# A change to a kernel

A Trainium2 kernel in raw Bass. Each change is traced through the code before it is run; then its result is given, and at the end why.

## The inputs

From the reference program:

~~~python
D_MODEL = 1024
BATCH = 1
SEQ = 256
DEPTH = 2
GRID_W = 64
CTX_LEN = 256
N_MIXERS = 3
N_MOD = 9
FFN_DIM = 2816
EPS = 1e-6
HYENA_ORDER = 2
HYENA_SHORT_K = 3
HYENA_EMB = 33
HYENA_BANDS = (HYENA_EMB - 1) // 2
HYENA_FILTER_HIDDEN = 64
HYENA_FAST_DECAY = 0.3
HYENA_SLOW_DECAY = 1.5
HYENA_DECAY_TARGET = 1e-2
SSM_INNER = 2 * D_MODEL
SSM_HEAD_DIM = 64
SSM_HEADS = SSM_INNER // SSM_HEAD_DIM
SSM_GROUPS = 8
HEADS_PER_GROUP = SSM_HEADS // SSM_GROUPS
SSM_STATE = 128
SSM_CONV_K = 3
SSM_CHUNK = 128
SSM_BC_DIM = SSM_GROUPS * SSM_STATE
SSM_CONV_DIM = SSM_INNER + 2 * SSM_BC_DIM
SSM_IN_DIM = SSM_INNER + SSM_CONV_DIM + 2 * SSM_HEADS
MLA_HEADS = 16
MLA_NOPE = 64
MLA_ROPE = 32
MLA_V = 64
MLA_Q_RANK = 768
MLA_KV_RANK = 256
MLA_QK = MLA_NOPE + MLA_ROPE
MLA_SCALE = MLA_QK ** -0.5
MLA_DOWN = MLA_Q_RANK + MLA_KV_RANK + MLA_ROPE
ROPE_AXIS = MLA_ROPE // 2
ROPE_BASE = 10000.0
Q_BLOCK = 128
N_HYENA = (DEPTH + N_MIXERS - 1) // N_MIXERS
N_MLA = DEPTH // N_MIXERS
~~~

The reference program's inputs, by name, type and shape:

~~~text
x: float32 [1, 256, 1024]
c: float32 [1, 1024]
ctx: float32 [1, 256, 1024]
c_ctx: float32 [1024]
ada_w: float32 [2, 1024, 9216]
ada_b: float32 [2, 9216]
ffn_in: float32 [2, 2, 1024, 5632]
ffn_out: float32 [2, 2, 2816, 1024]
hy_in_w: float32 [1, 1024, 3072]
hy_in_b: float32 [1, 3072]
hy_conv_w: float32 [1, 3, 3072]
hy_conv_b: float32 [1, 3072]
hy_pos_w1: float32 [1, 33, 64]
hy_pos_b1: float32 [1, 64]
hy_freq: float32 [1, 64]
hy_pos_w2: float32 [1, 64, 64]
hy_pos_b2: float32 [1, 64]
hy_pos_w3: float32 [1, 64, 4096]
hy_bias: float32 [1, 2, 1024]
hy_out_w: float32 [1, 1024, 1024]
hy_out_b: float32 [1, 1024]
mb_in_w: float32 [1, 1024, 6208]
mb_conv_w: float32 [1, 3, 4096]
mb_conv_b: float32 [1, 4096]
mb_dt_bias: float32 [1, 2, 32]
mb_A_log: float32 [1, 2, 32]
mb_D: float32 [1, 32]
mb_norm_w: float32 [1, 2048]
mb_out_w: float32 [1, 2048, 1024]
mla_w_down: float32 [0, 1024, 1056]
mla_q_norm: float32 [0, 768]
mla_w_uq: float32 [0, 768, 1536]
mla_kv_norm: float32 [0, 256]
mla_w_ukv: float32 [0, 256, 2048]
mla_w_o: float32 [0, 1024, 1024]
final_norm_w: float32 [1024]
~~~

## The kernel

This version passes the check below. Parts that the changes do not touch are left out, as marked.

~~~python
from contextlib import ExitStack, contextmanager
import concourse.bass as bass
from concourse import mybir
F32 = mybir.dt.float32
F32R = mybir.dt.float32r
ALU = mybir.AluOpType
ACT = mybir.ActivationFunctionType
AX = mybir.AxisListType
P = 128
D = 1024
DT = D // P
L = 256
NT = 2 * L
# ... lines 14 to 32 left out
class Ada:
    def __init__(self, plan, loads):
        self.load = plan["load"]
        plan["load"] += loads
        self.end = plan["load"]
def ada_place(tile):
    m = tile + FIRST_M
    return m // MODT, m % MODT
V_ADA = 0
# ... lines 42 to 56 stand in the diff
PI_DOWN = 3.1415925
class Chain:
    def __init__(self, eng, sem):
        self.eng, self.sem, self.base, self.n = eng, sem, 0, 0
    def mark(self, ins):
        ins.then_inc(self.sem, 1)
        self.n += 1
    def sync(self):
        self.eng.wait_ge(self.sem, self.base + self.n)
    def __call__(self, ins):
        self.mark(ins)
# ... lines 68 to 86 left out
        self.w, self.raw, self.q, self.h = plan["w"], plan["w"], plan["q"], plan["h"]
        self.gate, self.conv, self.zf, self.norm = plan["gate"], plan["conv"], plan["zf"], plan["norm"]
        for name, add in (("w", w), ("q", q), ("h", h), ("gate", gate),
                          ("conv", conv), ("zf", zf), ("norm", norm)):
            plan[name] += add
def build(nc, t, out, kscr, afscr, cscr):
    plan = dict(w=0, q=0, h=0, gate=1, conv=3, zf=3, norm=0)
    P0 = Place(plan, q=16, h=DT)
    ffn_in, ffn_out, norms = {}, {}, {}
# ... lines 96 to 101 left out
        ffn_in[key] = Place(plan, w=FT, q=FT, gate=FT)
        ffn_out[key] = Place(plan, w=2 * DT, h=DT)
# ... lines 104 to 110 left out
    HYDFT = Place(plan, w=2)
# ... lines 112 to 125 left out
    with ExitStack() as ctx:
        top = [16512]
        def at(name, shape, dt, offset):
            return nc.alloc_sbuf_tensor_at(name, shape, dt, offset=offset)
# ... lines 130 to 139 left out
        def sem(name):
            return ctx.enter_context(nc.semaphore(name))
        KB = 1024
# ... lines 143 to 151 left out
        big = room(88 * KB)
# ... lines 153 to 155 left out
        hyu = at("hyu", [P, 24, NT], F32, big + 40 * KB)
        kst = [at(f"kst{i}", [P, 5, 512], F32, big + 10 * i * KB) for i in range(2)]
        dft = at("dft", [P, 1280], F32, big + 20 * KB)
# ... lines 159 to 166 left out
        decay = at("decay", [P, 2, D], F32, big + 56 * KB)
# ... lines 168 to 179 left out
        raw = [sb(f"raw{i}", [CW]) for i in range(2)]
# ... lines 181 to 185 left out
        prod = [at(f"prod{i}", [P, 4, 512], F32, o_w + (8 + 16 * i) * KB) for i in range(2)]
        assert HYDFT.w % 2 == 0
        o = [o_w]
        def core(name, cols, parts=P):
# ... lines 190 to 199 left out
        mask = core("mask", [3, P])
        btok = at("btok", [P, 2, D], F32, o_w)
        tt = [sb(f"tt{i}", [NT]) for i in range(4)]
        o_tt = o_w + 32 * KB
        dts = at("dts", [P, 8, L], F32, o_tt)
        cb0 = at("cb0", [P, D], F32, o_tt + 4 * KB)
        pp = [sb(f"pp{i}", [NT]) for i in range(2)]
        csx = tt[0:2] + pp + [at(f"csx{i}", [P, 2 * L], F32, o_raw + (MBOUT.w + 1) % 2 * 8 * KB + 2 * i * KB)
# ... lines 208 to 214 stand in the diff
        ada_rawf = [at(f"ada_rawf{i}", [P, D], F32, big + (40 + 44 * i) * KB) for i in range(2)]
        ada_rawo = [at(f"ada_rawo{i}", [P, D], F32, o_xl + 4 * i * KB) for i in range(2)]
        ada_rawx = [at(f"ada_rawx{i}", [P, D], F32, big + (56 + 4 * i) * KB) for i in range(2)]
        ada_rawh = [at(f"ada_rawh{i}", [P, D], F32, big + 4 * i * KB) for i in range(2)]
# ... lines 219 to 221 left out
        vecs = sb("vecs", [V_ALL])
        mods = [sb(f"mods{i}", [MODT, 2]) for i in range(2)]
        small = sb("small", [129])
# ... lines 225 to 230 left out
        ident = small[:, 0:P]
        mask0 = small[:, P:P + 1]
        banks = [ctx.enter_context(nc.psum_tensor(f"banks{i}", [P, 2, 512], F32)) for i in range(4)]
        bank = [banks[i // 2][:, i % 2, :] for i in range(8)]
        raw_in = [sem(f"raw_in{i}") for i in range(2)]
# ... lines 236 to 245 left out
        s_dft = sem("s_dft")
# ... lines 247 to 253 left out
        p_ready = sem("p_ready")
# ... lines 255 to 269 left out
        dve_own = sem("dve_own")
# ... lines 271 to 292 left out
        y_hi = sem("y_hi")
        y_lo = sem("y_lo")
        vt_t = sem("vt_t")
# ... lines 296 to 303 stand in the diff
        cv_silu = sem("cv_silu")
        dt_v = sem("dt_v")
        dt_e = sem("dt_e")
# ... lines 307 to 357 left out
        def _(sp):
            def load(r, src, k, n):
                slot = r % 2
                dst = raw[slot][:, 0:k * n].rearrange("p (k n) -> p k n", n=n)
                sp.dma_start(dst, src).then_inc(raw_in[slot], 16)
# ... lines 363 to 376 left out
            def c_load(which, dst):
                sp.dma_start(dst[:], cscr[which].partition_broadcast(P)).then_inc(cb_in, 16)
            def ada_stream(pl, count, src, k, n, ada_pl, loads, pieces, every, bases):
                begin(pl)
                for j in range(count):
# ... lines 382 to 386 left out
                    if j == 1:
                        if pl.w:
                            sp.wait_ge(w_used, pl.w)
                        else:
                            sp.wait_ge(fil_mm, 16)
                            sp.wait_ge(p_ready, 16)
# ... lines 393 to 400 left out
            def ffn_out_src(view):
                return lambda m, half: view[:, half * 11:half * 11 + 11, ds(m * P, P)]
            def ffn_stream(key, view_in, view_out):
# ... lines 404 to 408 left out
                ada_stream(ffn_in[key], FT, ffn_in_src(view_in), 8, 256, ada_in_ffn[key], IN_LOADS, ada_rawf, 2, bases_in)
                ada_stream(ffn_out[key], 2 * DT, ffn_out_src(view_out), 11, P, ada_out_ffn[key], OUT_LOADS, ada_rawo, 2,
                           lambda: c_load(1, cb1o))
            def ffn_out_stream(pl, view):
                stream(pl, 2 * DT, ffn_out_src(view), 11, P)
            sp.dma_start(small[:], t["c_small"]).then_inc(s_cst, 16)
            for d in range(2):
# ... lines 416 to 422 stand in the diff
                    sp.dma_start(hT[:], rows(t["x_t"])).then_inc(s_x, 16)
                sp.dma_start(ada_k[k][:], t["ada_first"][k * P:k * P + P, :]).then_inc(k_in[k], 16)
            def one_base(key):
                sp.wait_ge(rms_bc, norms[key].norm + 1)
                c_load(1, cb1)
# ... lines 428 to 435 stand in the diff
                    sp.wait_ge(raw_in[1], 16 * ((HYDFT.raw + 1) // 2 + 1))
                if j >= 2:
                    sp.wait_ge(w_lo, HYOUT.w - 1 + j)
                load(HYOUT.raw + j, hyo_v[:, :, j * 256:j * 256 + 256], 8, 256)
# ... lines 440 to 443 left out
            load(DTP.raw, mbi_v[:, :, MB_IN - P:MB_IN], 8, P)
            for j in range(4):
                sp.wait_ge(w_lo, CP.w - 1 + j)
                load(CP.raw + j, mbi_v[:, :, INNER + 3072 + j * 256:INNER + 3328 + j * 256], 8, 256)
            for j in range(8):
                sp.wait_ge(w_lo, ZP.w - 1 + j)
                load(ZP.raw + j, mbi_v[:, :, j * 256:j * 256 + 256], 8, 256)
# ... lines 451 to 480 left out
        def _(act):
            def split_hi(n, cols, r_slot, r_uses, w_free):
                act.wait_ge(raw_in[r_slot], r_uses * 16)
                if w_free is not None and w_free > 0:
                    act.wait_ge(w_used, w_free)
                return act.activation(wh[n % 2][:, 0:cols], raw[r_slot][:, 0:cols], ACT.Copy).then_inc(w_hi, 1)
# ... lines 487 to 490 left out
            def hi_tile(q, uses, dst, src=None):
                act.wait_ge(p_ready, uses)
                act.activation(dst, src if src is not None else pp[q % 2][:, :], ACT.Copy).then_inc(p_hi, 1)
# ... lines 494 to 499 left out
            def norm_hi(key, layer, k0, n, w):
# ... lines 501 to 503 left out
                for k in range(DT):
                    act.wait_ge(p_ready, pl.q + k + 1)
# ... lines 506 to 514 left out
            def ffn(key, layer, k0, ada, after, n=NT):
                pi, po = ffn_in[key], ffn_out[key]
# ... lines 517 to 522 left out
                def pair(i, last):
                    act.wait_ge(w_used, i * 2 + (pi.w + 1))
                    act.wait_ge(p_ready, i * 2 + pi.q)
                    if n == L:
                        for u in range(2):
                            act.activation(tt[2 + u][:, 0:n], bank[u][:, n:2 * n], ACT.Copy).then_inc(half_in, 1)
# ... lines 529 to 535 left out
                        act.wait_ge(w_used, i * 2 + (pi.w + 2))
                        for u in range(2):
                            act.activation(acc[:, u * n:u * n + n], bank[2 + u][:, n:2 * n], ACT.Copy).then_inc(half_in, 1)
# ... lines 539 to 552 left out
                act.wait_ge(p_ready, pi.q + FT)
# ... lines 554 to 580 left out
            act.dma_start(vecs[:], t["vec_cols"]).then_inc(s_vec, 16)
# ... lines 582 to 589 left out
            act.activation(rs[:, 17:18], eps[:], ACT.Copy).then_inc(z_free, 3)
            act.activation(rs[:, 18:19], eps[:], ACT.Copy).then_inc(cv_silu, 2)
# ... lines 592 to 594 left out
            act.wait_ge(s_dft, 32)
            act.activation(dfh[:], dft[:], ACT.Copy).then_inc(dft_hi, 1)
# ... lines 597 to 652 left out
            def turned_hi(conv, j0, j1):
                for j in range(j0, j1):
                    act.wait_ge(vt_t, conv * 8 + j + 1)
                    act.activation(xh[:, TURN[j], :], bank[turn_bank(conv, j)][:], ACT.Copy).then_inc(vt_hi, 1)
            def hy_in_pair(i, last):
                for u in range(2):
                    if i == 2 and u == 0:
                        act.dma_start(par[64:128, 0:1], t["mb_dt_bias"][0].rearrange("d (h o) -> (d h) o", o=1)).then_inc(s_par, 16)
                        act.dma_start(par[64:128, 1:2], t["mb_A_log"][0].rearrange("d (h o) -> (d h) o", o=1)).then_inc(s_par, 16)
# ... lines 662 to 665 left out
                    if last and u == 1:
                        act.wait_ge(ada_av, 2 * ADA_HY.end)
                        act.dma_start(ksb[:], kscr).then_inc(spec_ld, 16)
                        act.wait_ge(raw_in[HYDFT.raw % 2], 16 * (HYDFT.raw // 2 + 1))
                        act.wait_ge(w_used, HYDFT.w - 1)
                        act.activation(wh[0][:, 0:1024], raw[0][:, 0:1024], ACT.Copy).then_inc(w_hi, 2)
# ... lines 672 to 674 left out
                    if last and u == 1:
                        turned_hi(0, 0, 2)
                    for s in range(2):
                        m = 2 * HY_ORDER[2 * i + u] + s
                        act.wait_ge(hy_ready, i * 4 + u * 2 + s + 1)
                        act.activation(tt[s][:], bank[2 * u + s][:], ACT.Identity,
# ... lines 681 to 692 stand in the diff
                if j:
                    split_hi(HYOUT.w + j, CW, r % 2, r // 2 + 1, HYOUT.w + j - 1)
                if j:
# ... lines 696 to 699 left out
            pl = ffn_in["01"]
            split_hi(pl.w, CW, pl.raw % 2, pl.raw // 2 + 1, pl.w - 1)
            ffn("01", 0, 6, True, ffn_in["10"])
# ... lines 703 to 705 left out
            def conv_chunk(pl, j, split, dst, n, t0):
                u, first = j % 2, pl.conv - 3
                act.wait_ge(w_used, pl.w + j + 1)
                for s in range(2):
                    m = j * 2 + s
                    act.wait_ge(cv_silu, first + m + 1)
                    act.activation(tt[t0 + s][:, 0:n], bank[2 * u + s][:, 0:n], ACT.Identity,
                                   bias=vecs[:, V_MB_CB + first + m:V_MB_CB + first + m + 1],
                                   scale=vecs[:, V_MB_CW + CONVT + first + m:V_MB_CW + CONVT + first + m + 1]).then_inc(cv_in, 1)
# ... lines 715 to 751 left out
            for b in range(4):
                act.wait_ge(tb_mm, b + 1)
                if b == 0:
                    act.dma_start(mask[:].rearrange("p a n -> p (a n)"), t["c_mask"]).then_inc(s_mask, 16)
                act.activation(btok[:, b // 2, (b % 2) * 512:(b % 2) * 512 + 512], bank[6 + b % 2][:],
                               ACT.Copy).then_inc(tb_out, 1)
            for g in range(GROUPS):
                act.wait_ge(st_mm, g + 1)
                act.activation(ssb[:, :, g * 256:g * 256 + 256], bank[4 + g % 2][:].rearrange("p (a n) -> p a n", a=2),
                               ACT.Copy).then_inc(st_out, 1)
# ... lines 762 to 768 left out
            def d_x(g):
                act.wait_ge(tr_mm, 8 + 2 * (g // 2) + 2)
                for m in (2 * g, 2 * g + 1):
                    act.activation(xb[:, 0, m, :], xb[:, 0, m, :], ACT.Copy, scale=dcol[:, m:m + 1]).then_inc(dx_done, 1)
# ... lines 773 to 790 left out
            act.wait_ge(raw_in[MBOUT.raw % 2], 16 * (MBOUT.raw // 2 + 1))
            act.activation(mwh[:], raw[MBOUT.raw % 2][:], ACT.Copy).then_inc(w_hi, 1)
# ... lines 793 to 799 left out
            for g in range(GROUPS):
                act.wait_ge(p_ready, MBN.q + g + 1)
                act.activation(ynh[:, 2 * g:2 * g + 2, :].rearrange("p a n -> p (a n)"), ppn[g % 4][:],
                               ACT.Copy).then_inc(p_hi, 1)
# ... lines 804 to 815 left out
        def _(dve):
            own = Chain(dve, dve_own)
            def split_lo(n_slot, count, cols, r_slot):
                dve.wait_ge(w_hi, count)
                dve.tensor_tensor(wl[n_slot][:, 0:cols], raw[r_slot][:, 0:cols],
                                  wh[n_slot][:, 0:cols].bitcast(F32), ALU.subtract).then_inc(w_lo, 1)
            def next_lo(pl, i, u, per, cols=CW):
                split_lo((pl.w + u + 1) % 2, i * per + (pl.w + u + 2), cols, (pl.raw + u + 1) % 2)
            def ada_weigh(n, pieces, c_ctx, bases, free=3):
                if bases:
                    dve.wait_ge(cb_in, 16 * bases)
                for i in range(2):
                    layer, m = ada_place(2 * n + i)
                    dve.wait_ge(ada_in[i], 16 * (n + 1))
                    half = 0.5 if m // DT in (2, 8) else 1.0
# ... lines 831 to 848 left out
            def norm(key, layer, k0, w, n=NT):
# ... lines 850 to 857 left out
                def second_lo():
                    dve.wait_ge(w_hi, w.w + 2)
                    dve.tensor_tensor(wl[second][:], raw[(w.raw + 1) % 2][:], wh[second][:].bitcast(F32),
                                      ALU.subtract).then_inc(w_lo, 1)
                def scaled(k):
                    if key in SCALED:
                        dve.wait_ge(xs_done, SCALED[key] * DT + k + 1)
                        dve.tensor_tensor(xt[:, k, :], xs[:, k, :], bank[7][:], ALU.mult).then_inc(p_ready, 1)
                        return
                    for g in range(n // L):
                        tok = slice(g * L, g * L + L)
                        ins = dve.scalar_tensor_tensor(xt[:, k, tok], hT[:, k, tok], m[:, DT * (k0 + 1) + k, g:g + 1],
                                                       bank[7][:, tok], ALU.mult, ALU.mult)
                    ins.then_inc(p_ready, 1)
                def low(k):
                    dve.wait_ge(p_hi, pl.q + k + 1)
                    for g in range(n // L):
                        tok = slice(g * L, g * L + L)
# ... lines 876 to 892 left out
            def ffn(key, layer, k0, ada, after, n=NT):
                norm(key, layer, k0, ffn_in[key], n)
                pi, po = ffn_in[key], ffn_out[key]
                def gate_lo(i):
                    for u in range(2):
                        dve.wait_ge(p_hi, i * 2 + (pi.q + u + 1))
                        dve.tensor_tensor(gl[:, i * 2 + u, 0:n], pp[(pi.q + u) % 2][:, 0:n],
                                          gh[:, i * 2 + u, 0:n].bitcast(F32), ALU.subtract).then_inc(p_lo, 1)
                def pair(i, last):
# ... lines 902 to 909 left out
                    if n == L:
                        dve.wait_ge(w_used, i * 2 + (pi.w + 1))
                        for u in range(2):
                            dve.wait_ge(half_in, i * 4 + u + 1)
                            dve.tensor_tensor(tt[2 + u][:, 0:n], tt[2 + u][:, 0:n], bank[u][:, 0:n], ALU.add).then_inc(half_sum, 1)
# ... lines 915 to 918 left out
                    dve.wait_ge(w_used, i * 2 + (pi.w + 2))
# ... lines 920 to 925 left out
                    for u in range(2):
                        dve.wait_ge(gate_ready, i * 2 + (pi.gate + u + 1))
                        pp_free(i * 2 + (pi.q + u))
                        dve.tensor_tensor(pp[(pi.q + u) % 2][:, 0:n], tt[u][:, 0:n],
                                          acc[:, u * n:u * n + n] if n == L else bank[2 + u][:, 0:n],
                                          ALU.mult).then_inc(p_ready, 1)
# ... lines 932 to 948 left out
            def take_mods():
# ... lines 950 to 952 left out
                dve.tensor_tensor(mods[0][:, 0:2 * DT, :].rearrange("p (g s) c -> p s g c", s=4),
                                  bank[7][:].rearrange("p (s g c) -> p s g c", s=4, g=4)[:, :, :, 0:2],
                                  vecs[:, V_ADA:V_ADA + 2 * DT].rearrange("p (g s) -> p s g", s=4).unsqueeze(3)
                                  .to_broadcast([P, 4, 4, 2]), ALU.add).then_inc(mods_out, 1)
# ... lines 957 to 968 left out
            def hidden(layer):
# ... lines 970 to 977 left out
                for part in TWO_PI:
                    own(dve.scalar_tensor_tensor(arg, cyc, -part, arg, ALU.mult, ALU.add))
# ... lines 980 to 984 left out
            for layer in range(2):
                rows_ = vecs[:, V_ADA + MODT * layer:V_ADA + MODT * layer + MODT].rearrange("p (i k) -> p i k", k=DT)
                own.mark(dve.tensor_scalar(rows_[:, 1:9:3, :], rows_[:, 1:9:3, :], 1.0, None, ALU.add))
                own.mark(dve.tensor_scalar(rows_[:, 2:9:6, :], rows_[:, 2:9:6, :], 0.5, None, ALU.mult))
# ... lines 989 to 991 left out
            dve.tensor_scalar(hsm[:, 2, :], hsm[:, 4, :], rs[:, 22:23], None, ALU.mult).then_inc(hid_odd, 1)
            def filter_tap(q):
                unit, n = q // 4, q % 4 // 2
# ... lines 995 to 1002 stand in the diff
                if unit > 1 and j == 0:
                    dve.wait_ge(spec_mm, 5 * (unit - 1))
                dve.tensor_tensor(fel[unit % 2][:, j % 2, j // 2, :], tapv[q % 4][:],
                                  feh[unit % 2][:, j % 2, j // 2, :].bitcast(F32), ALU.subtract).then_inc(p_lo, 1)
            dve.wait_ge(s_w3, 48)
            for q0, q1 in ((0, 8), (8, 12), (12, 16)):
                for q in range(q0, q1):
                    filter_tap(q)
                    if q == 1:
                        dve.wait_ge(dft_hi, 1)
                        dve.tensor_tensor(dfl[:], dft[:], dfh[:].bitcast(F32), ALU.subtract).then_inc(dft_lo, 1)
# ... lines 1014 to 1018 left out
            open_lo(ffn_in["00"])
# ... lines 1020 to 1023 left out
            def turned_lo(conv, j0, j1):
                for j in range(j0, j1):
                    b = TURN[j]
                    dve.wait_ge(vt_hi, conv * 8 + j + 1)
                    dve.tensor_tensor(xl[:, b, :], bank[turn_bank(conv, j)][:], xh[:, b, :].bitcast(F32),
                                      ALU.subtract).then_inc(vt_lo, 1)
            def hy_in_pair(i, last):
                for u in range(2):
                    if last and u == 1:
                        dve.wait_ge(w_hi, HYDFT.w + 2)
                        dve.tensor_tensor(wl[0][:, 0:1024], raw[0][:, 0:1024], wh[0][:, 0:1024].bitcast(F32),
                                          ALU.subtract).then_inc(w_lo, 2)
# ... lines 1036 to 1041 left out
                    for s in range(2):
                        m = 2 * HY_ORDER[2 * i + u] + s
                        src = tt[s][:].rearrange("p (a n) -> p a n", a=2)
                        dst = hyu[:, m, :].rearrange("p (a n) -> p a n", a=2)
# ... lines 1046 to 1051 left out
                        dve.scalar_tensor_tensor(dst[:, :, 0:L - 1], src[:, :, 1:L], tap(2), dst[:, :, 0:L - 1],
                                                 ALU.mult, ALU.add).then_inc(hy_ready, 1)
# ... lines 1054 to 1058 left out
            def spectrum(conv, unit):
                x = conv * 4 + unit
                for o, n in enumerate(HALVES):
                    ft = n % 2
                    a, b_ = (ft, 2 + ft) if n < 2 else (2 + ft, 4 if ft == 0 else ft)
                    dve.wait_ge(fwd_mm, 2 * x + o // 2 + 1)
                    c0 = x * 4 + o
                    if c0 >= 2:
                        dve.wait_ge(y_sum, c0 - 1)
                    w0, w1 = tt[2 * (o % 2)], tt[2 * (o % 2) + 1]
# ... lines 1069 to 1101 stand in the diff
                for um in range(2):
                    m = (j - 1) * 2 + um
                    if m == 6:
                        dve.wait_ge(hy_half, 1)
                    else:
                        dve.wait_ge(w_used, HYOUT.w + j)
                    for w in range(2):
                        own.mark(dve.tensor_scalar(
                            tt[2 + um][:, w * L:w * L + L], bank[(j - 1) % 2 * 2 + um][:, w * L:w * L + L],
                            vecs[:, V_HY_OUT_B + m:V_HY_OUT_B + m + 1], mods[0][:, 5 * DT + m, w:w + 1],
                            ALU.add, ALU.mult))
                    own.sync()
                    dve.tensor_tensor(hT[:, m, :], hT[:, m, :], tt[2 + um][:], ALU.add).then_inc(h_done, 1)
            open_lo(ffn_in["01"])
            ffn("01", 0, 6, True, ffn_in["10"])
            ffn("10", 1, 0, True, XB)
            norm("mb", 1, 3, XB)
            def taps(pl, i, u, s, n, t0):
                m = i * 4 + (u * 2 + s)
                first = pl.conv - 3
                src = bank[2 * u + s][:, 0:n].rearrange("p (a n) -> p a n", n=L)
                dst = tt[t0 + s][:, 0:n].rearrange("p (a n) -> p a n", n=L)
# ... lines 1124 to 1127 left out
                dve.scalar_tensor_tensor(dst[:, :, 0:L - 1], src[:, :, 1:L], tap(2), dst[:, :, 0:L - 1],
                                         ALU.mult, ALU.add).then_inc(conv_free, 1)
# ... lines 1130 to 1187 left out
            dve.tensor_tensor(dts[b, 3, :], rs[b, cx], pp[0][b, cx], ALU.subtract).then_inc(dt_v, 1)
# ... lines 1189 to 1202 left out
            def token_major(x):
                c, T = x % 8 // 2, x % 2
# ... lines 1205 to 1222 left out
            def exponents(h):
# ... lines 1224 to 1229 left out
                dve.scalar_tensor_tensor(d_[:, P:2 * P], af[:, 0, P:L], tkd[:, 1, h:h + 1], af[:, 1, P:L],
                                         ALU.add, ALU.min).then_inc(d_done, 1)
# ... lines 1232 to 1269 left out
            def normed(g):
# ... lines 1271 to 1278 left out
                ins.then_inc(p_ready, 1)
# ... lines 1280 to 1282 left out
            dve.tensor_tensor(wl[MBOUT.w % 2][:], raw[r][:], mwh[:].bitcast(F32), ALU.subtract).then_inc(w_lo, 1)
# ... lines 1284 to 1303 left out
        def _(pool):
            def lo_tile(q, uses, dst, hi):
                pool.wait_ge(p_hi, uses)
                n = dst.shape[-1]
                pool.tensor_tensor(dst, pp[q % 2][:, 0:n], hi.bitcast(F32), ALU.subtract).then_inc(p_lo, 1)
# ... lines 1309 to 1313 left out
            def add_square(pl, i, um, n):
                pool.wait_ge(sq_done, i * 2 + (pl.h + um + 1))
                pool.wait_ge(acc_done, i * 2 + (pl.h + um))
                pool.tensor_tensor(acc[:, 0:n], acc[:, 0:n], tt[um][:, 0:n], ALU.add).then_inc(acc_done, 1)
            def add_squares(pl, zeroed, n=NT):
                pool.wait_ge(acc_zero, zeroed)
                if pl.h == 0:
                    for i in range(DT // 2):
                        for um in range(2 if i < DT // 2 - 1 else 1):
# ... lines 1323 to 1325 left out
                            pool.tensor_tensor(acc[:, 0:n], acc[:, 0:n], tt[um][:, 0:n], ALU.add).then_inc(acc_done, 1)
# ... lines 1327 to 1330 left out
            def ffn(key, zeroed, n=NT):
                pi = ffn_in[key]
                pool.wait_ge(p_lo, pi.q + FT)
                clear(key, 2 * ada_in_ffn[key].end if key in ada_in_ffn else 0)
                add_squares(ffn_out[key], zeroed, n)
            pool.memset(acc[:], 0.0).then_inc(acc_zero, 1)
            add_squares(P0, 1)
            ffn("00", 2)
# ... lines 1339 to 1349 stand in the diff
            add_squares(HYOUT, 3)
            ffn("01", 4)
            ffn("10", 5)
# ... lines 1353 to 1359 left out
            for g in range(GROUPS):
                pool.wait_ge(p_hi, MBN.q + g + 1)
                pool.tensor_tensor(ynl[:, 2 * g:2 * g + 2, :].rearrange("p a n -> p (a n)"), ppn[g % 4][:],
                                   ynh[:, 2 * g:2 * g + 2, :].rearrange("p a n -> p (a n)").bitcast(F32),
                                   ALU.subtract).then_inc(p_lo, 1)
# ... lines 1365 to 1367 left out
        def _(pe):
# ... lines 1369 to 1445 left out
            def ffn(key, n=NT):
                if key != "00":
                    norm(key, n)
                pi, po = ffn_in[key], ffn_out[key]
                x0 = norms[key].q
                def pair(i):
                    if i == 0:
                        pe.wait_ge(gate_ready, pi.gate)
                        first_pair(pi, x0, n)
                    for u in range(2 if i else 0):
                        pe.wait_ge(w_lo, i * 2 + (pi.w + u + 1))
                        if u == 0:
                            pe.wait_ge(gate_ready, i * 2 + pi.gate)
                        else:
                            pe.wait_ge(p_ready, i * 2 + pi.q)
# ... lines 1461 to 1463 left out
                def mpair(i, last):
                    for um in range(2):
                        pe.wait_ge(h_done, i * 2 + (po.h + um - 1))
                        for half in range(2):
# ... lines 1468 to 1470 left out
                            if u == 0:
                                pe.wait_ge(p_lo, pi.q + FT - 2)
                            for kk in range(11):
                                k = half * 11 + kk
                                if k == FT - 2 and um == 0:
                                    pe.wait_ge(p_lo, pi.q + FT)
# ... lines 1477 to 1494 left out
            def filters(unit):
                c = unit // 2 * D + unit % 2 * 512
                for j in range(4):
                    if unit:
                        pe.wait_ge(p_ready, unit * 4 + j - 3)
# ... lines 1500 to 1502 left out
            def spectra(unit, k0, k1):
                for kt in range(k0, k1):
# ... lines 1505 to 1508 left out
                    for k in range(2):
                        pe.wait_ge(p_lo, unit * 4 + 2 * k + eo + 1)
                        lo = k * 512 + kt * P if kt < 4 else 1024 + k * P
                        dst, x_hi, x_lo = bank[4 + x % 2][:], feh[unit % 2][:, eo, k, :], fel[unit % 2][:, eo, k, :]
# ... lines 1513 to 1557 left out
                    two_tiles((HYIN.w + u) % 2, 2 * u, norms["hy"].q)
            for i in range(6):
                hy_pair(i, i == 5)
            def turn(conv, j0, j1):
# ... lines 1562 to 1568 stand in the diff
                        pe.wait_ge(vt_lo, j - 3)
                    for c in range(4):
                        ins = pe.transpose(bank[turn_bank(conv, j)][:, c * P:c * P + P],
                                           hyu[:, (0 if conv else 16) + (b % 2) * 4 + c, (b // 2) * P:(b // 2) * P + P], ident)
                    ins.then_inc(vt_t, 1)
            def transform(conv, unit):
                x = conv * 4 + unit
                seg, half = unit // 2, unit % 2
                for o, ft in enumerate(HALVES):
                    if x and o % 2 == 0:
                        pe.wait_ge(cm_mul, 4 * x - 2 + o)
                    elif x == 0 and o:
                        pe.wait_ge(z_free, HYIN.zf + 21 + ft)
                    for k in range(2):
                        b = (2 * seg + k) * 2 + half
                        pe.wait_ge(vt_lo, conv * 8 + 2 * unit + k + 1)
# ... lines 1585 to 1605 stand in the diff
            pe.wait_ge(w_lo, HYDFT.w + 2)
            pe.wait_ge(z_free, HYIN.zf + 22)
            for conv in range(2):
                transform(conv, 0)
                turn(conv, 4, 8)
                if conv == 0:
# ... lines 1612 to 1624 stand in the diff
                pe.wait_ge(w_lo, HYOUT.w + j + 1)
                if j > 1:
                    pe.wait_ge(h_done, HYOUT.h + 2 * j - 2)
# ... lines 1628 to 1680 left out
            def turn_x(x):
                seg, c4, T = 1 - x // 8, x % 8 // 2, x % 2
# ... lines 1683 to 1799 left out
            for j in range(2, DT):
                pe.wait_ge(w_lo, MBOUT.w + j + 1)
                pe.wait_ge(h_done, MBOUT.h + j - 1)
                for k in range(IT):
                    ins = mm3(bank[4 + j % 2][:, 0:L], (MBOUT.w + j) % 2, k * P, ynh[:, k, :], ynl[:, k, :], k == 0, k == IT - 1)
# ... lines 1805 to 1811 stand in the diff
    n = 2 * L
    f32 = np.float32
    tok = np.arange(L)
    ang = 2 * math.pi * ((tok[:, None] * np.arange(L)[None, :]) % n) / n
    alt = np.where(tok % 2, -1.0, 1.0)
    cos, sin = np.cos(ang), -np.sin(ang)
    im = sin.copy()
    im[:, 0] = alt
# ... lines 1820 to 1832 stand in the diff
    a = (f32(2.0 * math.pi / L) * tok.astype(f32)[:, None] * bands[None, :]).astype(f32)
    z = np.concatenate([tl[:, None], np.cos(a), -np.sin(a)], 1)
    deltas = np.abs(np.linspace(math.log(1e-2) / 1.5, math.log(1e-2) / 0.3, D, dtype=f32))
    dec = np.exp(-tl[:, None] * deltas[None, :]).reshape(2, P, D).transpose(1, 0, 2).reshape(P, 2 * D)
    small = np.concatenate([np.eye(P), np.ones((P, 1))], 1)
    small[0, P] = 0
    s, tt_ = np.arange(P)[:, None], np.arange(P)[None, :]
    f = np.where(tt_ >= s, 1.0, 0.0)
# ... lines 1841 to 1847 stand in the diff
    vec = np.concatenate([np.reshape(a[n], (-1, P)) for n in VEC_ROWS], 0).T
    c = np.concatenate([np.reshape(a[n], (DT, P)) for n in ("c", "c_ctx")], 0)
    w = a["ada_w"]
    rest = np.concatenate([w[0][:, 2 * D:].T, w[1].T], 0)
    pos = np.zeros((P, HPK), np.float32)
    pos[0:33, 0:256] = _constants()["c_z"]
    for h in range(2):
        pos[0:33, 256 + 64 * h:320 + 64 * h] = a["hy_pos_w1"][0]
        pos[0:64, 384 + 64 * h:448 + 64 * h] = a["hy_pos_w2"][0]
        for n, name in enumerate(("hy_pos_b1", "hy_freq", "hy_pos_b2")):
            pos[64 * h:64 * h + 64, 512 + n] = a[name][0]
    return {k: np.ascontiguousarray(v) for k, v in dict(
        x_t=x, vec_cols=vec, c_rows=c, c_cols=c.T, ada_first=w[0][:, :2 * D], ada_rest=rest, hy_pos=pos).items()}
# ... lines 1861 to 1879 left out
~~~

## The check

Each version is built for the chip and then run in the instruction-level simulator with its race detector on. The run must end, and the outputs must be finite and agree with the reference within bounds. A version can fail by a data race, a semaphore race, a deadlock, NaN or inf, wrong values, a read of memory that it has not written, or a refusal by the build. The simulator fills memory that was never written with NaN and refuses most reads of bytes that still belong to an earlier tile.

## Change 1, to the kernel above

~~~diff
--- before.py
+++ after.py
@@ -42,15 +42,14 @@
 V_HY_IN_B = 144
 V_HY_CW = 168
 V_HY_CB = 240
-V_HY_BIAS = 264
-V_HY_OUT_B = 280
-V_MB_CW = 288
-V_MB_CB = 384
-V_MB_NORM = 416
-V_FINAL = 432
-V_ALL = 440
+V_HY_OUT_B = 264
+V_MB_CW = 272
+V_MB_CB = 368
+V_MB_NORM = 400
+V_FINAL = 416
+V_ALL = 424
 HPK = 256 + 128 + 128 + 3
-VEC_ROWS = ("ada_b", "hy_in_b", "hy_conv_w", "hy_conv_b", "hy_bias", "hy_out_b", "mb_conv_w", "mb_conv_b",
+VEC_ROWS = ("ada_b", "hy_in_b", "hy_conv_w", "hy_conv_b", "hy_out_b", "mb_conv_w", "mb_conv_b",
             "mb_norm_w", "final_norm_w")
 TWO_PI = (6.28125, 0.0019350051879882812, 3.019916050561733e-07)
 ROUND = 12582912.0
@@ -208,7 +207,10 @@
                              for i in range(4)]
         tapv = pp + tt[2:4]
         ppn = pp + tt[0:2]
-        inverse = at("inverse", [P, 4, L], F32, o_tt + 8 * KB)
+        inverse = at("inverse", [P, 4, P], F32, o_tt + 8 * KB)
+        mirror = [at(f"mirror{i}", [P, 4, L], F32, big + (72 + 4 * i) * KB) for i in range(2)]
+        odd = [at(f"odd{i}", [P, 4, P], F32, big + (80 + 2 * i) * KB) for i in range(2)]
+        brow = [at(f"brow{i}", [1, n], F32, big + o * KB) for i, (n, o) in enumerate(((1024, 51), (768, 85), (256, 55)))]
         o_acc = top[0]
         acc = sb("acc", [NT])
         rs = sb("rs", [NT])
@@ -296,8 +298,12 @@
         vt_hi = sem("vt_hi")
         vt_lo = sem("vt_lo")
         fwd_mm = sem("fwd_mm")
+        s_brow = sem("s_brow")
         cm_mul = sem("cm_mul")
         y_sum = sem("y_sum")
+        odd_mm = sem("odd_mm")
+        odd_out = sem("odd_out")
+        mirrored = sem("mirrored")
         inv_mm = sem("inv_mm")
         inv_out = sem("inv_out")
         cv_in = sem("cv_in")
@@ -416,7 +422,9 @@
                 sp.dma_start(w3[64 * d:64 * d + 64, :].rearrange("p (o j) -> p o j", o=2),
                              t["hy_pos_w3"][0].rearrange("p (o e j) -> p o e j", o=2, e=2)[:, :, d, :]).then_inc(s_w3, 16)
             sp.dma_start(decay[:], t["c_decay"].rearrange("p (a n) -> p a n", a=2)).then_inc(s_w3, 16)
-            sp.dma_start(dft[:, 0:1024], t["c_dft1"][:, 0:1024]).then_inc(s_dft, 16)
+            for i, (c, a, b) in enumerate(((0, 0, 1024), (1, 0, 768), (1, 768, 1024))):
+                sp.dma_start(brow[i][:], t["hy_bias"][0, c:c + 1, a:b]).then_inc(s_brow, 16)
+            sp.dma_start(dft[:, 0:1024], t["c_dft1"]).then_inc(s_dft, 16)
             sp.dma_start(dft[:, 1024:1280], t["c_dft2"]).then_inc(s_dft, 16)
             for k in range(DT):
                 if k == 2:
@@ -428,8 +436,8 @@
             ffn_stream("00", ffi_v[0][0], ffo_v[0][0])
             ada_stream(HYIN, 12, lambda i, u: hyi_v[:, :, ds(HY_ORDER[2 * i + u] * 256, 256)], 8, 256, ADA_HY, HY_LOADS, ada_rawh, 2, lambda: one_base("hy"))
             begin(HYDFT)
-            load(HYDFT.raw, t["c_dft1"][:, 0:1024].rearrange("p (k n) -> p k n", n=256), 4, 256)
-            sp.dma_start(inverse[:].rearrange("p a n -> p (a n)"), t["c_dft1"][:, 1024:2048]).then_inc(raw_in[1], 16)
+            load(HYDFT.raw, t["c_dfc"].rearrange("p (k n) -> p k n", n=256), 4, 256)
+            sp.dma_start(inverse[:].rearrange("p a n -> p (a n)"), t["c_inv"]).then_inc(raw_in[1], 16)
             begin(HYOUT)
             for j in range(4):
                 if j == 1:
@@ -681,12 +689,24 @@
                                        bias=vecs[:, V_HY_IN_B + m:V_HY_IN_B + m + 1]).then_inc(z_free, 1)
             for i in range(6):
                 hy_in_pair(i, i == 5)
+            def odd_part(y):
+                act.wait_ge(odd_mm, y + 1)
+                if y >= 2:
+                    act.wait_ge(mirrored, y - 1)
+                act.activation(odd[y % 2][:].rearrange("p a n -> p (a n)"), bank[5][:], ACT.Copy).then_inc(odd_out, 1)
             turned_hi(0, 2, 8)
-            turned_hi(1, 0, 8)
+            for y in range(3):
+                odd_part(y)
+            turned_hi(1, 0, 2)
+            odd_part(3)
+            turned_hi(1, 2, 8)
+            for y in range(4, 7):
+                odd_part(y)
             act.wait_ge(fwd_mm, 16)
             split_hi(HYOUT.w, CW, HYOUT.raw % 2, HYOUT.raw // 2 + 1, None)
+            odd_part(7)
             for k in range(DT):
-                act.wait_ge(inv_out, 24 + k + 1)
+                act.wait_ge(inv_out, 7 if k < 4 else 8 + (k - 4) // 2)
                 act.activation(xh[:, k, :], hyu[:, 8 + k, :], ACT.Copy).then_inc(y_hi, 1)
             for j in range(4):
                 r = HYOUT.raw + j
@@ -995,8 +1015,21 @@
                 dve.wait_ge(fil_mm, q + 1)
                 if q >= 4:
                     dve.wait_ge(p_lo, q - 3)
-                dve.tensor_tensor(tapv[q % 4][:], bank[q % 4][:], decay[:, n, unit % 2 * 512:unit % 2 * 512 + 512],
-                                  ALU.mult).then_inc(p_ready, 1)
+                ins = dve.tensor_tensor(tapv[q % 4][:], bank[q % 4][:], decay[:, n, unit % 2 * 512:unit % 2 * 512 + 512],
+                                        ALU.mult)
+                if q % 4 == 0:
+                    own(ins)
+                    if q == 0:
+                        dve.wait_ge(s_brow, 48)
+                    at0 = tapv[0][0:1, :]
+                    if unit < 3:
+                        row = brow[unit // 2][:, unit % 2 * 512:unit % 2 * 512 + 512]
+                        ins = dve.tensor_tensor(at0, at0, row, ALU.add)
+                    else:
+                        own.mark(dve.tensor_tensor(at0[:, 0:256], at0[:, 0:256], brow[1][:, 512:768], ALU.add))
+                        ins = dve.tensor_tensor(at0[:, 256:512], at0[:, 256:512], brow[2][:], ALU.add)
+                        own.sync()
+                ins.then_inc(p_ready, 1)
             def filter_lo(q):
                 dve.wait_ge(p_hi, q + 1)
                 unit, j = q // 4, q % 4
@@ -1069,33 +1102,37 @@
                     own.mark(dve.tensor_tensor(w0[:], bank[ft][:], ksb[:, 2 * conv + unit % 2, a, :], ALU.mult))
                     dve.tensor_tensor(w1[:], bank[2 + ft][:], ksb[:, 2 * conv + unit % 2, b_, :],
                                       ALU.mult).then_inc(cm_mul, 1)
-            def convolved(conv, unit, c0, c1):
-                y = conv * 4 + unit
-                seg, half = unit // 2, unit % 2
-                for c in range(c0, c1):
-                    ch = half * 4 + c
-                    tok = slice(seg * L, seg * L + L)
-                    src = hyu[:, (16 if conv == 0 else 0) + ch, tok]
-                    if c % 2 == 0:
-                        dve.wait_ge(inv_mm, 2 * y + c // 2 + 1)
-                    own(dve.scalar_tensor_tensor(src, src, vecs[:, V_HY_BIAS + 8 * conv + ch:V_HY_BIAS + 8 * conv + ch + 1],
-                                                 bank[4 + c // 2][:, (c % 2) * L:(c % 2) * L + L], ALU.mult, ALU.add))
-                    dst = hyu[:, (0 if conv == 0 else 8) + ch, tok]
-                    dve.tensor_tensor(dst, dst, src, ALU.mult).then_inc(inv_out, 1)
+            def mirrored_part(y, c0, c1):
+                if c0 == 0:
+                    dve.wait_ge(odd_out, y + 1)
+                    if y >= 2:
+                        dve.wait_ge(inv_out, y - 1)
+                dve.wait_ge(inv_mm, y + c0 // 2 + 1)
+                even = bank[4][:].rearrange("p (c n) -> p c n", n=P)[:, c0:c1, :]
+                o = odd[y % 2][:, c0:c1, :]
+                own.mark(dve.tensor_tensor(mirror[y % 2][:, c0:c1, 0:P], even, o, ALU.add))
+                return dve.tensor_tensor(mirror[y % 2][:, c0:c1, L - 1:P - 1:-1], even, o, ALU.subtract)
+            def mirrored_out(y):
+                mirrored_part(y, 0, 4).then_inc(mirrored, 1)
+            def gated_rows(seg, half, c0, c1):
+                return hyu[:, 8 + 4 * half + c0:8 + 4 * half + c1, seg * L:seg * L + L]
             for conv in range(2):
                 spectrum(conv, 0)
                 turned_lo(conv, 4, 8)
                 for unit in range(1, 4):
                     spectrum(conv, unit)
-                    convolved(conv, unit - 1, 0, 4)
+                    mirrored_out(4 * conv + unit - 1)
                 if conv == 0:
                     turned_lo(1, 0, 2)
-                    convolved(0, 3, 0, 2)
+                    mirrored_out(3)
                     turned_lo(1, 2, 4)
-                    convolved(0, 3, 2, 4)
-                    dve.wait_ge(inv_out, 16)
+            dve.wait_ge(mirrored, 7)
+            dve.tensor_tensor(gated_rows(1, 0, 0, 4), gated_rows(1, 0, 0, 4), mirror[0][:], ALU.mult).then_inc(inv_out, 1)
             split_lo(HYOUT.w % 2, HYOUT.w + 1, CW, HYOUT.raw % 2)
-            convolved(1, 3, 0, 4)
+            for c in (0, 2):
+                own(mirrored_part(7, c, c + 2))
+                x = gated_rows(1, 1, c, c + 2)
+                dve.tensor_tensor(x, x, mirror[1][:, c:c + 2, :], ALU.mult).then_inc(inv_out, 1)
             for j in range(1, 5):
                 if j < 4:
                     split_lo((HYOUT.w + j) % 2, HYOUT.w + j + 1, CW, (HYOUT.raw + j) % 2)
@@ -1339,11 +1376,17 @@
             clear("hy", 2 * ADA_HY.end)
             for x in range(8):
                 if x > 1:
-                    pool.wait_ge(inv_mm, 2 * x - 2)
+                    pool.wait_ge(inv_mm, x - 1)
                 for o, n in enumerate(HALVES):
                     pool.wait_ge(cm_mul, x * 4 + o + 1)
                     pool.tensor_tensor(prod[x % 2][:, n, :], tt[2 * (o % 2)][:], tt[2 * (o % 2) + 1][:],
                                        ALU.subtract if n < 2 else ALU.add).then_inc(y_sum, 1)
+                if 1 <= x <= 6:
+                    y = x - 1
+                    pool.wait_ge(mirrored, y + 1)
+                    row = 8 * (y // 4) + 4 * (y % 2)
+                    z = hyu[:, row:row + 4, y % 4 // 2 * L:y % 4 // 2 * L + L]
+                    pool.tensor_tensor(z, z, mirror[y % 2][:], ALU.mult).then_inc(inv_out, 1)
             for k in range(DT):
                 pool.wait_ge(y_hi, k + 1)
                 pool.tensor_tensor(xl[:, k, :], hyu[:, 8 + k, :], xh[:, k, :].bitcast(F32), ALU.subtract).then_inc(y_lo, 1)
@@ -1562,7 +1605,7 @@
                 for j in range(j0, j1):
                     x, b = conv * 8 + j, TURN[j]
                     if conv:
-                        pe.wait_ge(inv_out, 4 * (j // 2) + 4 if j < 4 else 16)
+                        pe.wait_ge(inv_out, j // 2 + 1 if j < 4 else 4)
                         if j >= 2:
                             pe.wait_ge(vt_lo, 8 + j - (1 if j < 4 else 3))
                     elif j >= 4:
@@ -1585,21 +1628,20 @@
                         ins = mm3(bank[ft][:], 0, k * 512 + ft * P, xh[:, b, :], xl[:, b, :], k == 0, k == 1)
                     if o % 2:
                         ins.then_inc(fwd_mm, 1)
-            def back(conv, unit, c0, c1):
-                y = conv * 4 + unit
+            def back(y):
                 pe.wait_ge(y_sum, 4 * y + 4)
-                for c in range(c0, c1):
-                    if c % 2 == 0:
-                        if unit:
-                            pe.wait_ge(inv_out, 4 * (y - 1) + c + 2)
-                        else:
-                            pe.wait_ge(vt_lo, conv * 8 + 8)
-                    dst = bank[4 + c // 2][:, (c % 2) * L:(c % 2) * L + L]
-                    for ft in range(4):
-                        ins = pe.matmul(dst, prod[y % 2][:, ft, c * P:c * P + P], inverse[:, ft, :],
-                                        start=ft == 0, stop=ft == 3)
-                    if c % 2:
-                        ins.then_inc(inv_mm, 1)
+                if y:
+                    pe.wait_ge(mirrored, y)
+                if y % 4 == 0:
+                    pe.wait_ge(vt_lo, 2 * y + 8)
+                for b, ft0 in ((5, 2), (4, 0)):
+                    for c in range(4):
+                        for ft in (ft0, ft0 + 1):
+                            ins = pe.matmul(bank[b][:, c * P:c * P + P], prod[y % 2][:, ft, c * P:c * P + P],
+                                            inverse[:, ft, :], start=ft == ft0, stop=ft == ft0 + 1)
+                        if y == 7 and b == 4 and c == 1:
+                            ins.then_inc(inv_mm, 1)
+                    ins.then_inc(odd_mm if b == 5 else inv_mm, 1)
             pe.wait_ge(hy_ready, 2 + 8)
             pe.wait_ge(ada_av, 2 * ADA_HY.end)
             turn(0, 0, 4)
@@ -1612,13 +1654,12 @@
                     pe.wait_ge(raw_in[1], 16 * ((HYDFT.raw + 1) // 2 + 1))
                 for unit in range(1, 4):
                     transform(conv, unit)
-                    back(conv, unit - 1, 0, 4)
+                    back(4 * conv + unit - 1)
                 if conv == 0:
                     turn(1, 0, 2)
-                    back(0, 3, 0, 2)
+                    back(3)
                     turn(1, 2, 4)
-                    back(0, 3, 2, 4)
-            back(1, 3, 0, 4)
+            back(7)
             pe.wait_ge(cm_mul, 32)
             pe.matmul(bank[0][:, 0:1], ones[:], ones[:, 0:1], start=True, stop=True).then_inc(w_used, 2)
             for j in range(4):
@@ -1805,7 +1846,7 @@
                 ins.then_inc(w_used, 1)
             ffn("11", n=L)
             norm("fin", L)
-_INS = ['ffn_in', 'ffn_out', 'hy_in_w', 'hy_pos_w3', 'hy_out_w', 'mb_in_w', 'mb_dt_bias', 'mb_A_log', 'mb_D', 'mb_out_w']
+_INS = ['ffn_in', 'ffn_out', 'hy_in_w', 'hy_pos_w3', 'hy_bias', 'hy_out_w', 'mb_in_w', 'mb_dt_bias', 'mb_A_log', 'mb_D', 'mb_out_w']
 def _constants():
     import math
     import numpy as np
@@ -1820,13 +1861,14 @@
     cos2 = cos.copy()
     cos2[:, 0] = alt
     fwd = np.concatenate([cos, im], 1)
-    inv_re = 2 * cos.T / n
-    inv_re[0] /= 2
-    inv_im = 2 * sin.T / n
-    inv_im[0] = alt / n
-    inv = np.concatenate([inv_re, inv_im], 0)
-    dft1 = np.concatenate([fwd.reshape(2, P, 512).transpose(1, 0, 2).reshape(P, 1024),
-                           inv.reshape(4, P, L).transpose(1, 0, 2).reshape(P, 1024)], 1)
+    dft1 = fwd.reshape(2, P, 512).transpose(1, 0, 2).reshape(P, 1024)
+    mid = math.pi * ((2 * tok[:, None] - (L - 1)) * np.arange(L)[None, :] % (2 * n)) / n
+    mid_im = -np.sin(mid)
+    mid_im[:, 0] = -np.sin(math.pi * ((2 * tok - (L - 1)) * L % (2 * n)) / n)
+    dfc = np.concatenate([np.cos(mid), mid_im], 1).reshape(2, P, 512).transpose(1, 0, 2).reshape(P, 1024)
+    weight = np.where(np.arange(L) == 0, 1.0, 2.0)[:, None] / n
+    inv = np.concatenate([np.cos(mid[0:P]).T * weight, mid_im[0:P].T * weight], 0)
+    inv = inv.reshape(4, P, P).transpose(1, 0, 2).reshape(P, 512)
     dft2 = cos2[:, 0:P].reshape(2, P, P).transpose(1, 0, 2).reshape(P, 256)
     tl = np.linspace(0.0, 1.0, L, dtype=f32)
     bands = np.linspace(1e-4, 15, 16, dtype=f32)
@@ -1841,7 +1883,7 @@
     b = np.where(tt_ <= s, 1.0, 0.0)
     mask = np.concatenate([f, b, f], 1)
     return {k: np.ascontiguousarray(v, dtype=f32) for k, v in
-            dict(c_dft1=dft1, c_dft2=dft2, c_z=z.T, c_decay=dec, c_small=small, c_mask=mask).items()}
+            dict(c_dft1=dft1, c_dft2=dft2, c_dfc=dfc, c_inv=inv, c_z=z.T, c_decay=dec, c_small=small, c_mask=mask).items()}
 def _layouts(a):
     import numpy as np
     x = np.concatenate([a["x"][0].T, a["ctx"][0].T], 1)
~~~

### Trace

1. Hunks in order.
- vecs: `V_HY_BIAS` removed, later offsets fall by 16, `V_ALL` 424.
- SBUF: `inverse` becomes [P,4,128]; new `mirror[0..1]` at big+72/76 KB, `odd[0..1]` at 80/82 KB, `brow` at 51, 85, 55 KB.
- New semaphores `s_brow`, `odd_mm`, `odd_out`, `mirrored`.
- SP: three `brow` loads; `c_dft1`, `c_dfc`, `c_inv` sources.
- ACT: `odd_part` copies bank[5] to `odd`; new `inv_out` waits.
- DVE `filter_tap`: bias added to partition 0 of `tapv[0]`, new `own` calls, `p_ready` increment moved.
- DVE: `convolved` replaced by `mirrored_part`, tail gating.
- Pool: `inv_mm` wait changed, gating multiply for y 0..5.
- PE: `turn` wait, new `back(y)` on banks 5 and 4.
- Host: `hy_bias` input, new constants.

2. Offsets. `hy_bias` is 2×1024 values, 16 rows of 128. 264+8=272, +96=368, +32=400, +16=416, +8=424. These match the new `VEC_ROWS`.

3. Placement. `brow[0]` is 4 KB at 51..55; `brow[2]` 1 KB at 55..56, ending where `decay` (56..64) starts; `brow[1]` 3 KB at 85..88, ending at the `room(88 * KB)` limit exactly: 85×1024+3072 = 90112 = 88×1024. `ada_rawf` sits at 40..44 and 84..88, so `ada_rawf[1]` overlaps `brow[1]`. Is its load ordered after the last read of `brow[1]`? That read is at q=12, and `sp.wait_ge(p_ready, 16)` stands at j == 1 of the first `ada_stream`. Step 5 tests what that value covers. Other tensors in `big` are declared on left-out lines.

4. `filter_tap` by hand.
- q=0: multiply, then `own(ins)`. `Chain.__call__` begins with `self.mark(ins)`; its rest is left out, and the removed `convolved` used it ahead of a dependent read. Then `wait_ge(s_brow, 48)`, the full count of three DMAs, and the add with `brow[0][:, 0:512]` carries `p_ready` to 1.
- q=4: `brow[0][:, 512:1024]`. q=8: `brow[1][:, 0:512]`. Each add carries its `p_ready` increment.
- q=12, unit 3: first add A on `at0[:, 0:256]` with `brow[1][:, 512:768]` is marked on `dve_own`. Second add B on `at0[:, 256:512]` is issued next. Then `own.sync()` waits for A, and only afterwards `ins.then_inc(p_ready, 1)` is attached to B, which already precedes that wait.
- All operands start at partition 0 in SBUF, legal for VectorE.

5. Does `p_ready` = 13 prove A is complete? The increment fires when B completes. B has no wait on A, and the sync stands behind B, so it orders only later DVE instructions. ACT's `hi_tile` does `act.wait_ge(p_ready, uses)` and reads its source; the call for the filter taps is left out, but `filter_lo` waits on `p_hi` and reads `feh`, so a high copy of `tapv` exists. The Trainium skill, "PSUM — Partial Sum Buffer", states that the VectorE queue is strict FIFO, which is issue order. Against that, the kernel's own spectrum code marks `w0` with `own.mark`, increments `cm_mul` on the later `w1` multiply only, and Pool reads both tiles after `cm_mul`. That line pair shows the same shape. The printed lines show no wait for A's own increment by a reader at `p_ready` 13. A reader at 14 or above is covered, because q=13's multiply follows the sync; SP's wait for 16 therefore closes step 3. The exposure of columns 0:256 stays a suspicion.

6. Counts. `odd_mm` 8, `odd_out` 8. `inv_mm`: one per y, two for y=7, total 9; DVE waits y+1, and 8 then 9 for y=7. `mirrored`: y 0..6, total 7. `inv_out`: Pool 6, DVE 1, then 2, total 9. ACT waits 7 for k<4, 8 for k=4,5, 9 for k=6,7. All reachable.

7. `inv_out` has two producers. Can DVE's increment overtake Pool's sixth? Pool's sixth (x=6, y=5) needs `mirrored` 6. DVE's first increment follows `wait_ge(mirrored, 7)`; `mirrored_part(6)` waited `inv_out` ≥ 5 only. So DVE has observed Pool's fifth increment (y=4), not the sixth. Pool at x=6 runs four subtractions gated by `cm_mul` 28, then the y=5 multiply. DVE order: spectrum(1,2), mirrored_out(5), spectrum(1,3), mirrored_out(6). `spectrum` x=7 waits `y_sum` up to 30, produced at Pool x=7, after the y=5 multiply in Pool program order, with no wait on its completion. `mirrored_out(6)` needs back(6), which needs only `y_sum` 28. Value 6 can thus be reached by either increment. Who waits at 6? `mirrored_part(7, 0, 2)` waits `inv_out` ≥ 6, after DVE's own increment. DVE's own increment plus five from Pool meets 6 without the y=5 multiply. That wait is meant to protect `mirror[1]`, which Pool reads for y=5 and DVE rewrites for y=7. The other waits there, `odd_out` 8 and `inv_mm` 8, follow back(7), which follows `y_sum` 32, later Pool instructions. The Trainium skill, "GPSIMD Engine Reference", states each Q7 core is in order on its own partitions, and completion needs all cores, so `y_sum` 30 in practice trails the y=5 multiply. On that footing the sixth increment precedes DVE's, and the order is 6 Pool, 7 DVE.

8. Bank 4 at y=7. `inv_mm` reaches 8 after c=1. DVE then reads `bank[4]` columns 0:256 on all 128 partitions, while PE continues c=2,3 writing `bank[4]` columns 256:512, with no wait between. The old code put c=0,1 in bank 4 and c=2,3 in bank 5, so this overlap is new. The PSUM page cited in step 5 says a TensorE write and a VectorE read of one bank and quadrant collide even at disjoint columns. Nothing orders the four matmuls of c=2,3 against the two reads of `mirrored_part(7, 0, 2)`: the wait for 9 comes only before the second part. This is an unordered same-bank pair on every schedule.

9. Other bank reuse. back(y) waits `mirrored` ≥ y; DVE waited `odd_out` ≥ y before that, so ACT's bank 5 read and DVE's bank 4 subtract are complete. The add in `mirrored_part` precedes the subtract unsynchronised but only in queue order. `odd[y % 2]` reuse waits `mirrored` y−1. `turn_bank` is left out, so its overlap with banks 4 and 5 cannot be traced. Each c opens its group with `start` and closes it before the next c, so cleared bits lose nothing.

10. Deadlock. PE: transform(0,1), back(0) needs `y_sum` 4 and `vt_lo` 8; ACT `turned_hi(0, 2, 8)` precedes `odd_part(0)`. `turn(1,0,2)` needs `inv_out` 1, from Pool x=1. `turn(1,4,8)` needs 4: Pool x=4 needs `cm_mul` 20, from spectrum(1,0), which precedes `turned_lo(1,4,8)`, and `mirrored` 4, issued earlier. No cycle appears. The reversed slice `L - 1:P - 1:-1` covers 255..128, 128 elements, matching `even`.

11. Weighing. The bank 4 pair of step 8 is unordered by construction and ranks first. The q=12 exposure and the mixed-producer `inv_out` wait are only possible; the former would also be a data race, the latter a semaphore race met at about the same point. The forecast is a data race.

Verdict before the run: it fails with a data race (chance of passing: 30 in 100).

### Result

The version failed with a data race.

~~~text
PsumBankConflict: PSUM bank conflict (core 0): DVE READ(banks2) and the earlier PE WRITE(banks2) both use PSUM bank 4, partitions 0-31, and nothing orders them: the earlier instruction is PE instruction #2742 and engine DVE is only synchronized with PE instructions through #2738.
Prior Instruction I-10049 :  PE Matmult out=[dt.float32@banks2_set+384:[[1024, 128], [1, 128]]] in=[dt.float32@inverse_125_set+128:[[512, 128], [1, 128]], dt.float32@prod1_96_set+896:[[2048, 128], [1, 128]]] start_tensor_calc=False stop_tensor_calc=True tile_size=(128, 128) tile_position=(0, 0)  update:S[inv_mm]++1
Current Instruction I-4251 : DVE TensorTensor wait:S[inv_mm]>=8 out=[dt.float32@mirror1_127_set:[[1024, 128], [256, 2], [1, 128]]] in=[dt.float32@banks2_set:[[1024, 128], [1, 256]], dt.float32@odd1_129_set:[[512, 128], [1, 256]]] op=AluOpType.add  update:S[dve_own]++1
~~~

## Trying a fix

Step 8 found this fault. The DVE add passes `inv_mm` 8 at PE #2738 (`c == 1`), four matmuls before PE #2742 writes `banks2` column 384. One increment after `c == 3`, with both halves waiting for 8, supplies the missing order without needing another bank.

~~~diff
--- before.py
+++ after.py
@@ -1108,5 +1108,5 @@
                     if y >= 2:
                         dve.wait_ge(inv_out, y - 1)
-                dve.wait_ge(inv_mm, y + c0 // 2 + 1)
+                dve.wait_ge(inv_mm, y + 1)
                 even = bank[4][:].rearrange("p (c n) -> p c n", n=P)[:, c0:c1, :]
                 o = odd[y % 2][:, c0:c1, :]
@@ -1640,6 +1640,4 @@
                             ins = pe.matmul(bank[b][:, c * P:c * P + P], prod[y % 2][:, ft, c * P:c * P + P],
                                             inverse[:, ft, :], start=ft == ft0, stop=ft == ft0 + 1)
-                        if y == 7 and b == 4 and c == 1:
-                            ins.then_inc(inv_mm, 1)
                     ins.then_inc(odd_mm if b == 5 else inv_mm, 1)
             pe.wait_ge(hy_ready, 2 + 8)
~~~

Each `back(y)` now raises `inv_mm` once, after its last write to bank 4, so 8 closes the pair. The total falls from 9 to 8, and the printed waits reach at most 8. The later `inv_out` increments are ordered through `y_sum`. What remains is the unexecuted tail and the final values, whose transform algebra appears consistent by hand; a pass is likely. Chance of passing: 85 in 100.

The patched version passed the check.

The run confirms that one `inv_mm` increment after bank 4's last write removes the conflict, and the check reports no second failure behind it; the patched version was not run on a chip. The patch cures the fault. It gives up the early start of the first half beside the c=2,3 matmuls, which a separate bank for those columns could keep. The gating multiply stays in two halves. Neither hunk was tested alone.

## Why change 1 failed

The Trainium skill, "PSUM — Partial Sum Buffer", decides it: TensorE may not write a bank and quadrant while VectorE reads it, even at disjoint columns. Before the change, `bank[4 + c // 2]` put each increment at the end of a bank.

On a chip, if the accesses overlap, that page gives `PSUM_COLLISION`, status 1004 and wrong reads; not run.

The trace in hindsight. Step 8 decided it, with the right bank, wait value and four matmuls.

Step 3 is false in "Other tensors in `big` are declared on left-out lines": `hyu` is printed, 48 KB at 40..88, and overlaps `brow`, `mirror` and `odd`. That overlap went untraced. Step 7's "four subtractions" is false: `ALU.subtract if n < 2 else ALU.add` subtracts only for `n < 2`. Step 7 is also wrong that back(6) "needs only `y_sum` 28": `pe.wait_ge(mirrored, y)` makes it wait for `mirrored` 6 as well. Step 4's "All operands start at partition 0 in SBUF" holds for the adds only: the multiply reads `bank[q % 4]`, which is in PSUM.

Steps 3, 4, 5 and 9 rested on left-out lines (`Chain.__call__`, the `hi_tile` call, the `ada_rawf` load, `turn_bank`). The patched version keeps the lines doubted in steps 5 and 7, so the checker accepts them; that settles nothing about the chip. For step 7, the wait for `y_sum` 30 places Pool's sixth `inv_out` increment ahead of DVE's first, so its "Value 6 can thus be reached by either increment" does not hold, as the end of that step finds.

To carry over. When a semaphore increment is placed partway through a run of matmuls so that another engine can access PSUM early, check that every remaining matmul that writes the same bank and quadrant is ordered after that access; disjoint columns do not separate the two engines.
